# Hybrid block of attention, state-space branch and gated feed-forward with norms

A Trainium2 kernel in Tile, and a series of changes to it. Each change is traced through the code, then its result is given.

The kernel streams 1024-column weight units through four `raw` buffers, and `prep` splits each into a high part on ScalarE and a low residue on VectorE, five units ahead of its use. TensorE accumulates three products per weight block (high by high, high by low, low by high) in PSUM tiles named `acc`, and `evac` finishes each block except `dn3`, which the code after the unit loop finishes. Side work runs in generators (`g_norm1`, `g_ssm`, `g_attn`, `g_act`, `g_norm2`, `g_pre`) that `step_gens` advances at most once per unit, after that unit's matmuls and before its evacuation. `g_ssm` is a filler: after five unconditional steps in the opening loop, it advances only while an estimated VectorE backlog over TensorE is at most `SLACK`. Each tile takes its slot at its first write, and dependencies between reads and writes follow the order in which the code issues them.

## The inputs

The reference program's inputs, by name, type and shape:

~~~text
x: float32 [1, 256, 2048]
attn_norm_g: float32 [1, 2048]
w_in: float32 [1, 2048, 5888]
b_in: float32 [1, 5888]
attn_sinks: float32 [1, 16]
ssm_a_re: float32 [1, 32, 64]
ssm_a_im: float32 [1, 32, 64]
ssm_log_dt: float32 [1, 32]
ssm_b_re: float32 [1, 32, 64, 16]
ssm_b_im: float32 [1, 32, 64, 16]
ssm_c_re: float32 [1, 32, 16, 64]
ssm_c_im: float32 [1, 32, 16, 64]
ssm_d: float32 [1, 512]
w_glu: float32 [1, 512, 1024]
b_glu: float32 [1, 1024]
w_branch_attn: float32 [1, 1024, 2048]
w_branch_ssm: float32 [1, 512, 2048]
w_out: float32 [1, 2048, 2048]
ffn_norm_g: float32 [1, 2048]
w_up: float32 [1, 2048, 11264]
conv_w: float32 [1, 3, 5632]
conv_b: float32 [1, 5632]
w_down: float32 [1, 5632, 2048]
final_norm_g: float32 [2048]
~~~

## The kernel

This version passes the check below.

~~~python
import math
from contextlib import ExitStack
import concourse.bass as bass
import concourse.tile as tile
from concourse import mybir
from concourse._compat import with_exitstack
F32 = mybir.dt.float32
F32R = mybir.dt.float32r
I32 = mybir.dt.int32
AF = mybir.ActivationFunctionType
ALU = mybir.AluOpType
AX = mybir.AxisListType
P = 128
T = 256
NK = 16
D_MODEL = 2048
D_FF = 5632
NFF = D_FF // P
EPS = 1e-6
NJ = 16
LOOK = 5
TAIL = 3
WARM = 12
UNIT_NS = 2621.0
SLACK = 9000.0
G_COLS = {"ag": (0, 16), "fg": (16, 16), "fin": (32, 16)}
P_COLS = {}
_o = 0
for _n, _w in (("are", 16), ("aim", 16), ("ldt", 16), ("bin", 46), ("bglu", 8), ("d", 4), ("cb", 44), ("cw", 132),
               ("sink", 16)):
    P_COLS[_n] = (_o, _w)
    _o += _w
NPAR = _o
SLOPES = [2.0 ** (-8.0 * (h + 1) / 16.0) for h in range(16)]
LOG2E = 1.4426950408889634
MAGIC = 1.5 * 2.0 ** 23
def _pieces(v, n, bits):
    out = []
    for _ in range(n - 1):
        e = math.floor(math.log2(abs(v)))
        q = 2.0 ** (e - bits + 1)
        p = math.floor(v / q) * q
        out.append(p)
        v -= p
    out.append(v)
    return out
TWO_PI = _pieces(2.0 * math.pi, 5, 9)
LN2 = _pieces(math.log(2.0), 2, 14)
def _blocks():
    out = [("q0", NK, 4), ("kv", NK, 2), ("u", NK, 4), ("q1", NK, 4)]
    out += [(f"ga{c}", NK, 4) for c in range(4)]
    out += [(f"gs{c}", NK, 4) for c in range(4)]
    out += [(f"A{c}", 8, 4) for c in range(3)]
    out += [("glu0", 4, 4), ("glu1", 4, 4), ("A3", 8, 4)]
    out += [(f"S{c}", 4, 4) for c in range(4)]
    out += [(f"o{c}", NK, 4) for c in range(4)]
    out += [(f"up{c}", NK, 4) for c in range(22)]
    out += [(f"dn{c}", NFF, 4) for c in range(4)]
    return out
class Tally:
    ns = 0.0
def _free(ap):
    n = 1
    for d in ap.shape[1:]:
        n *= d
    return n
def dve_ns(name, a, k):
    o = k["out"] if "out" in k else a[0]
    n = _free(a[1]) if name == "tensor_reduce" else _free(o)
    rate = {"reciprocal": 6.3, "tensor_scalar": 0.53, "tensor_copy": 0.53, "memset": 0.3}.get(name, 1.042)
    return 70.0 + rate * n + (70.0 if n < 300 else 0.0)
def pe_ns(name, a, k):
    n = _free(a[0])
    return 2.5 + n * 0.4167 * (4 if name == "matmul" and a[1].dtype == F32 else 1)
class Counted:
    def __init__(self, engine, tally, cost):
        self._e, self._t, self._c = engine, tally, cost
    def __getattr__(self, name):
        fn = getattr(self._e, name)
        def call(*a, **k):
            self._t.ns += self._c(name, a, k)
            return fn(*a, **k)
        return call
@with_exitstack
def hybrid_block_kernel(
    ctx: ExitStack,
    tc: tile.TileContext,
    xT: bass.AP,
    wst: bass.AP,
    gpar: bass.AP,
    par: bass.AP,
    cst: bass.AP,
    ssmb: bass.AP,
    ssmc: bass.AP,
    out: bass.AP,
):
    nc = tc.nc
    load_v, load_pe = Tally(), Tally()
    V, S, PE = Counted(nc.vector, load_v, dve_ns), nc.scalar, Counted(nc.tensor, load_pe, pe_ns)
    base = ctx.enter_context(tc.tile_pool(name="base", bufs=1))
    strm = ctx.enter_context(tc.tile_pool(name="strm", bufs=1))
    accp = ctx.enter_context(tc.tile_pool(name="accp", bufs=2, space=bass.MemoryType.PSUM))
    axp = ctx.enter_context(tc.tile_pool(name="axp", bufs=1, space=bass.MemoryType.PSUM))
    ctx.enter_context(tc.manual_schedule())
    def open_pool(name):
        cm = tc.tile_pool(name=name, bufs=1)
        return cm, cm.__enter__()
    def close_pool(cm):
        cm.__exit__(None, None, None)
    gp = base.tile([P, 48], F32, tag="gp", name="gp")
    pr = base.tile([P, NPAR], F32, tag="pr", name="pr")
    eps = base.tile([P, 1], F32, tag="eps", name="eps")
    ones = base.tile([P, P], F32, tag="ones", name="ones")
    ident = base.tile([P, P], F32, tag="ident", name="ident")
    rs = base.tile([P, T], F32, tag="rs", name="rs1")
    hb = base.tile([P, 40], F32, tag="hb", name="hb")
    Ah = base.tile([P, NK, T], F32R, tag="Ah", name="xgh")
    Al = base.tile([P, NK, T], F32R, tag="Al", name="xgl")
    mid_cm, mid = open_pool("mid")
    X = mid.tile([P, NK, T], F32, tag="tS", name="x_in")
    ath = mid.tile([P, 8, T], F32R, tag="ath", name="ath")
    atl = mid.tile([P, 8, T], F32R, tag="atl", name="atl")
    p1_cm, p1 = open_pool("p1")
    cs = p1.tile([P, 384], F32, tag="cs", name="cs")
    bT = p1.tile([P, 4, 2, P], F32, tag="bT", name="bT")
    cT = p1.tile([P, 2, NJ, 32], F32, tag="cT", name="cT")
    uY = p1.tile([P, 4, T], F32, tag="uY", name="uY")
    kvT = p1.tile([P, 2, T], F32, tag="kvT", name="kvT")
    vtok = p1.tile([P, 2, P], F32, tag="vtok", name="vtok")
    dist = cs
    def G(name, i):
        o = G_COLS[name][0]
        return gp[:, o + i : o + i + 1]
    def pcol(name, i=0, n=1):
        o = P_COLS[name][0]
        return pr[:, o + i : o + i + n]
    blocks = _blocks()
    units = []
    for name, K, m in blocks:
        kw = 1024 // (m * P)
        for k0 in range(0, K, kw):
            units.append((name, K, m, k0, kw))
    NU = len(units)
    raws = {}
    def load(u, parts=1):
        if u >= NU:
            return
        raws[u] = strm.tile([P, 1024], F32, tag="raw", name=f"raw{u}", bufs=4)
        n = 1024 // parts
        for i in range(parts):
            nc.sync.dma_start(raws[u][:, i * n : (i + 1) * n], wst[u, :, i * n : (i + 1) * n])
    prepped = {}
    def prep(i, parts=1):
        if i >= NU:
            return
        raw = raws.pop(i)
        hi = strm.tile([P, 1024], F32R, tag="whi", name=f"whi{i}", bufs=LOOK)
        lo = strm.tile([P, 1024], F32R, tag="wlo", name=f"wlo{i}", bufs=LOOK)
        n = 1024 // parts
        for j in range(parts):
            sl = slice(j * n, (j + 1) * n)
            S.copy(hi[:, sl], raw[:, sl])
            V.tensor_tensor(lo[:, sl], raw[:, sl], hi[:, sl].bitcast(F32), op=ALU.subtract)
        prepped[i] = (hi, lo)
        if i >= 4:
            load(i + 4)
    def split(dh, dl, src):
        S.copy(dh, src)
        V.tensor_tensor(dl, src, dh.bitcast(F32), op=ALU.subtract)
    def bc(ap, n):
        return ap.unsqueeze(1).to_broadcast([P, n, ap.shape[-1]])
    def xg(k, gname):
        S.activation(Ah[:, k], X[:, k], AF.Identity, scale=G(gname, k))
        V.scalar_tensor_tensor(out=Al[:, k], in0=X[:, k], scalar=G(gname, k), in1=Ah[:, k].bitcast(F32),
                               op0=ALU.mult, op1=ALU.subtract)
    def rstd(ss, nm, v, y):
        S.activation(v, ss, AF.Identity, bias=eps, scale=1.0 / D_MODEL)
        S.activation(y, v, AF.Sqrt)
        V.reciprocal(y, y)
        V.tensor_tensor(nm, y, y, op=ALU.mult)
        V.scalar_tensor_tensor(out=nm, in0=nm, scalar=-0.5, in1=v, op0=ALU.mult, op1=ALU.mult)
        V.scalar_tensor_tensor(out=y, in0=nm, scalar=1.5, in1=y, op0=ALU.add, op1=ALU.mult)
    def fold(sq):
        V.tensor_tensor(sq[:, 0:2], sq[:, 0:2], sq[:, 2:4], op=ALU.add)
        V.tensor_tensor(sq[:, 0], sq[:, 0], sq[:, 1], op=ALU.add)
    V.memset(ones, 1.0)
    V.memset(eps, EPS)
    S.activation(hb[:, 0:1], eps, AF.Identity)
    nc.sync.dma_start(gp, gpar)
    nc.sync.dma_start(X[:, 0:1], xT[:, 0:1])
    load(0, 2)
    nc.sync.dma_start(X[:, 1:2], xT[:, 1:2])
    nc.sync.dma_start(pr[:, 0:48], par[:, 0:48])
    for i in range(1, 4):
        nc.sync.dma_start(X[:, 2 * i : 2 * i + 2], xT[:, 2 * i : 2 * i + 2])
        load(i)
    warm = axp.tile([P, P], F32, tag="at", name="warm", bufs=2)
    for i in range(WARM):
        PE.matmul(warm, ones, ones, start=True, stop=True)
    st = {}
    bq8 = base.tile([P, 8], F32, tag="bq8", name="bq8")
    def ev_u(acc):
        V.tensor_tensor(uY, acc, bc(rs, 4), op=ALU.mult)
        for i in range(4):
            S.activation(uY[:, i], uY[:, i], AF.Identity, bias=pcol("bin", i))
    def ev_kv(acc):
        V.tensor_tensor(kvT, acc, bc(rs, 2), op=ALU.mult)
        for i in range(2):
            S.activation(kvT[:, i], kvT[:, i], AF.Identity, bias=pcol("bin", 4 + i))
    def ev_q(b, acc):
        if b == 0:
            st["qT"] = p1.tile([P, 8, T], F32, tag="qT", name="qT")
        qT = st["qT"]
        d = qT[:, 4 * b : 4 * b + 4]
        V.scalar_tensor_tensor(out=d, in0=acc, scalar=0.125, in1=bc(rs, 4), op0=ALU.mult, op1=ALU.mult)
        for i in range(4 * b, 4 * b + 4):
            S.activation(qT[:, i], qT[:, i], AF.Identity, bias=bq8[:, i : i + 1])
    def ev_gate(dst, b, off, acc):
        d = dst[:, 4 * b : 4 * b + 4]
        V.tensor_tensor(d, acc, bc(rs, 4), op=ALU.mult)
        for i in range(4 * b, 4 * b + 4):
            S.activation(dst[:, i], dst[:, i], AF.Tanh, bias=hb[:, off + i : off + i + 1], scale=0.5)
    def g_norm1():
        sq = mid.tile([P, 2, 4, T], F32, tag="tA", name="sq1")
        v = p1.tile([P, 2], F32, tag="sv1", name="sv1")
        y = p1.tile([P, 2], F32, tag="sy1", name="sy1")
        t2 = p1.tile([P, 2], F32, tag="st1", name="st1")
        dg = p1.tile([P, 2, P], F32, tag="ot", name="dg")
        S.activation(sq[:, 0], X[:, 0:4], AF.Square)
        for b in range(1, 4):
            S.activation(sq[:, 1], X[:, 4 * b : 4 * b + 4], AF.Square)
            V.tensor_tensor(sq[:, 0], sq[:, 0], sq[:, 1], op=ALU.add)
            if b < 3:
                yield 1
        fold(sq[:, 0])
        yield 2
        ss = axp.tile([P, 2], F32, tag="at", name="ssn1", bufs=2)
        for h in range(2):
            PE.matmul(ss[:, h : h + 1], sq[:, 0, 0, h * P : (h + 1) * P], ones[:, 0:1], start=True, stop=True)
        yield 1
        rstd(ss, t2, v, y)
        for h in range(2):
            V.tensor_scalar(dg[:, h], ident, y[:, h : h + 1], None, op0=ALU.mult)
        V.tensor_scalar(hb[:, 0:32], pcol("bin", 14, 32), 0.5, None, op0=ALU.mult)
        V.tensor_scalar(hb[:, 32:40], pcol("bglu", 0, 8), 0.5, None, op0=ALU.mult)
        V.tensor_scalar(bq8, pcol("bin", 6, 8), 0.125, None, op0=ALU.mult)
        yield 2
        ps = axp.tile([P, 2, P], F32, tag="at", name="rsb", bufs=2)
        for h in range(2):
            PE.matmul(ps[:, h], ones, dg[:, h], start=True, stop=True)
        yield 1
        S.copy(rs, ps.rearrange("p h t -> p (h t)"))
    def g_ssm():
        sp = p1.tile([P, 22, NJ], F32, tag="sp", name="sp")
        ki = p1.tile([P, NJ], I32, tag="ki", name="ki")
        E128 = p1.tile([P, 3, NJ], F32, tag="E128", name="E128")
        def t(i):
            return sp[:, i]
        def tt(o, a, b, op):
            V.tensor_tensor(o, a, b, op=op)
        def ts(o, a, s1, op0, s2=None, op1=None):
            if s2 is None:
                V.tensor_scalar(o, a, s1, None, op0=op0)
            else:
                V.tensor_scalar(o, a, s1, s2, op0=op0, op1=op1)
        def stt(o, a, s, b, op0, op1):
            V.scalar_tensor_tensor(out=o, in0=a, scalar=s, in1=b, op0=op0, op1=op1)
        def expo(dst, src, w0):
            xc, kf, r, q = t(w0), t(w0 + 1), t(w0 + 2), t(w0 + 3)
            yield ts(xc, src, -87.0, ALU.max, 88.0, ALU.min)
            yield ts(kf, xc, LOG2E, ALU.mult, MAGIC, ALU.add)
            yield ts(kf, kf, MAGIC, ALU.subtract)
            yield stt(r, kf, -LN2[0], xc, ALU.mult, ALU.add)
            yield stt(r, kf, -LN2[1], r, ALU.mult, ALU.add)
            yield ts(q, r, 1.0 / 5040.0, ALU.mult)
            for c in (1.0 / 720.0, 1.0 / 120.0, 1.0 / 24.0, 1.0 / 6.0, 0.5, 1.0):
                yield stt(q, q, c, r, ALU.add, ALU.mult)
            yield ts(ki, kf, 127.0, ALU.add, 2.0 ** 23, ALU.mult)
            yield stt(dst, q, 1.0, ki.bitcast(F32), ALU.add, ALU.mult)
        def angle():
            yield tt(th, aim, dt, ALU.mult)
            yield ts(n, th, 1.0 / (2.0 * math.pi), ALU.mult, MAGIC, ALU.add)
            yield ts(n, n, MAGIC, ALU.subtract)
            yield stt(r, n, -TWO_PI[0], th, ALU.mult, ALU.add)
            for pc in TWO_PI[1:]:
                yield stt(r, n, -pc, r, ALU.mult, ALU.add)
            yield ts(r, r, -3.1415925, ALU.max, 3.1415925, ALU.min)
        def recip_den():
            yield tt(t1, are, are, ALU.mult)
            yield tt(t2, aim, aim, ALU.mult)
            yield tt(t1, t1, t2, ALU.add)
            yield V.reciprocal(den, t1)
        def together(a, b, group):
            k = 0
            live = [a, b]
            while live:
                for c in list(live):
                    try:
                        next(c)
                    except StopIteration:
                        live.remove(c)
                k += 1
                if k % group == 0:
                    yield 1
        are, aim, ldt = pcol("are", 0, NJ), pcol("aim", 0, NJ), pcol("ldt", 0, NJ)
        dt, mag, th, n, r, sn, cn, sh, abr, abi, zr, zi, t1, t2, t3, t4, den, ar = [t(i) for i in range(18)]
        yield from together(expo(dt, ldt, 18), recip_den(), 5)
        tt(ar, are, dt, ALU.mult)
        yield from together(angle(), expo(mag, ar, 18), 5)
        S.activation(sn, r, AF.Sin)
        S.activation(sh, r, AF.Sin, scale=0.5)
        yield 1
        tt(abi, mag, sn, ALU.mult)
        tt(cn, sh, sh, ALU.mult)
        ts(cn, cn, -2.0, ALU.mult, 1.0, ALU.add)
        tt(t3, abi, are, ALU.mult)
        tt(abr, mag, cn, ALU.mult)
        tt(t2, abi, aim, ALU.mult)
        ts(abr, abr, 1.0, ALU.subtract)
        tt(t4, abr, aim, ALU.mult)
        tt(t1, abr, are, ALU.mult)
        tt(t3, t3, t4, ALU.subtract)
        tt(t1, t1, t2, ALU.add)
        tt(zi, t3, den, ALU.mult)
        tt(zr, t1, den, ALU.mult)
        yield 1
        E = base.tile([P, 2, NJ, P], F32, tag="X", name="E")
        V.memset(E[:, 0, :, 0:1], 1.0)
        V.memset(E[:, 1, :, 0:1], 0.0)
        V.tensor_copy(E[:, 0, :, 1:2], cn.unsqueeze(2))
        V.tensor_copy(E[:, 1, :, 1:2], sn.unsqueeze(2))
        L = 1
        while L < P:
            cnt = L if L < 64 else 63
            jn = min(NJ, 256 // L) if L < 64 else 2
            for j0 in range(0, NJ, jn):
                js = slice(j0, j0 + jn)
                a = p1.tile([P, 2, jn, cnt], F32, tag="T1", name=f"ea{L}_{j0}", bufs=2)
                b = p1.tile([P, 2, jn, cnt], F32, tag="T2", name=f"eb{L}_{j0}", bufs=2)
                lr = E[:, 0:1, js, L : L + 1].to_broadcast([P, 2, jn, cnt])
                li = E[:, 1:2, js, L : L + 1].to_broadcast([P, 2, jn, cnt])
                src = E[:, :, js, 1 : cnt + 1]
                if L == 64:
                    for j in range(jn):
                        S.activation(a[:, :, j], src[:, :, j], AF.Identity, scale=E[:, 0, j0 + j, L : L + 1])
                        S.activation(b[:, :, j], src[:, :, j], AF.Identity, scale=E[:, 1, j0 + j, L : L + 1])
                    yield 1
                else:
                    tt(a, src, lr, ALU.mult)
                    tt(b, src, li, ALU.mult)
                tt(E[:, 0, js, L + 1 : L + 1 + cnt], a[:, 0], b[:, 1], ALU.subtract)
                tt(E[:, 1, js, L + 1 : L + 1 + cnt], a[:, 1], b[:, 0], ALU.add)
                if L >= 8:
                    yield 1
            L *= 2
        er, ei = E[:, 0, :, 64], E[:, 1, :, 64]
        tt(t1, er, er, ALU.mult)
        tt(t2, ei, ei, ALU.mult)
        tt(E128[:, 0], t1, t2, ALU.subtract)
        tt(t1, er, ei, ALU.mult)
        ts(E128[:, 1], t1, 2.0, ALU.mult)
        ts(E128[:, 2], t1, -2.0, ALU.mult)
        yield 1
        while "consts" not in st:
            yield 1
        def z3(a):
            return a.unsqueeze(2).to_broadcast([P, NJ, 32])
        wa = p1.tile([P, NJ, 32], F32, tag="T1", name="cwa", bufs=2)
        wb = p1.tile([P, NJ, 32], F32, tag="T2", name="cwb", bufs=2)
        tt(wa, cT[:, 0], z3(zi), ALU.mult)
        tt(wb, cT[:, 1], z3(zi), ALU.mult)
        tt(cT[:, 0], cT[:, 0], z3(zr), ALU.mult)
        tt(cT[:, 1], cT[:, 1], z3(zr), ALU.mult)
        tt(cT[:, 0], cT[:, 0], wb, ALU.subtract)
        stt(cT[:, 1], cT[:, 1], -1.0, wa, ALU.mult, ALU.subtract)
        yield 1
        def bE(ri, j):
            return E[:, ri, j].unsqueeze(1).unsqueeze(1).to_broadcast([P, 2, 2, P])
        def pq_mm(j):
            c, i = j // 4, j % 4
            rows = slice(32 * i, 32 * i + 32)
            pq = axp.tile([P, 2, 2, P], F32, tag="pq", name=f"pq{j}")
            for ri in range(2):
                PE.matmul(pq[:, ri], bT[rows, c, ri], uY[rows, c], start=True, stop=True,
                          tile_position=(32 * i, 0))
            return pq
        while "u" not in st:
            yield 1
        pq = pq_mm(0)
        yield 1
        yps = {}
        def y_mm(j, x):
            c, i = j // 4, j % 4
            if i == 0:
                yps[c] = axp.tile([P, T], F32, tag="yp", name=f"yp{c}")
            o = yps[c][32 * i : 32 * i + 32]
            PE.matmul(o, cT[:, 0, j], x[:, 0], start=True, stop=False, tile_position=(0, 32 * i))
            PE.matmul(o, cT[:, 1, j], x[:, 1], start=False, stop=True, tile_position=(0, 32 * i))
        def y_ev(c):
            stt(uY[:, c], uY[:, c], pcol("d", c), yps[c], ALU.mult, ALU.add)
        x = None
        for j in range(NJ):
            a = p1.tile([P, 2, 2, P], F32, tag="T1", name=f"va{j}", bufs=2)
            b = p1.tile([P, 2, 2, P], F32, tag="T2", name=f"vb{j}", bufs=2)
            tt(a, pq, bE(0, j), ALU.mult)
            tt(b, pq, bE(1, j), ALU.mult)
            tt(a[:, 0], a[:, 0], b[:, 1], ALU.add)
            tt(a[:, 1], a[:, 1], b[:, 0], ALU.subtract)
            yield 1
            if j:
                y_mm(j - 1, x)
            Z = p1.tile([P, 2, 2, P], F32, tag="Z", name=f"z{j}", bufs=2)
            ini = p1.tile([P, 4], F32, tag="ini", name=f"ini{j}", bufs=2)
            mb = mag[:, j : j + 1].to_broadcast([P, P])
            for ri in range(2):
                V.tensor_tensor_scan(Z[:, ri, 0], mb, a[:, ri, 0], 0.0, op0=ALU.mult, op1=ALU.add)
            ts(ini[:, 2:4], Z[:, :, 0, 127], E128[:, 0, j : j + 1], ALU.mult)
            stt(ini[:, 0:1], Z[:, 1, 0, 127:128], E128[:, 2, j : j + 1], ini[:, 2:3], ALU.mult, ALU.add)
            stt(ini[:, 1:2], Z[:, 0, 0, 127:128], E128[:, 1, j : j + 1], ini[:, 3:4], ALU.mult, ALU.add)
            for ri in range(2):
                V.tensor_tensor_scan(Z[:, ri, 1], mb, a[:, ri, 1], ini[:, ri : ri + 1], op0=ALU.mult, op1=ALU.add)
            yield 1
            if j + 1 < NJ:
                pq = pq_mm(j + 1)
            x = p1.tile([P, 2, 2, P], F32, tag="T1", name=f"xa{j}", bufs=2)
            b = p1.tile([P, 2, 2, P], F32, tag="T2", name=f"xb{j}", bufs=2)
            tt(x, Z, bE(0, j), ALU.mult)
            tt(b, Z, bE(1, j), ALU.mult)
            tt(x[:, 0], x[:, 0], b[:, 1], ALU.subtract)
            tt(x[:, 1], x[:, 1], b[:, 0], ALU.add)
            if j % 4 == 0 and j:
                y_ev(j // 4 - 1)
            yield 2
        yield 1
        y_mm(NJ - 1, x)
        yield 1
        y_ev(3)
        st["ssm_done"] = True
    def g_attn():
        qT = st["qT"]
        nsink = p1.tile([P, 16], F32, tag="nsink", name="nsink")
        V.tensor_scalar(nsink, pcol("sink", 0, 16), -1.0, None, op0=ALU.mult)
        vp = axp.tile([P, 2, P], F32, tag="at", name="vp", bufs=2)
        for n in range(2):
            PE.transpose(vp[:, n], kvT[:, 1, n * P : (n + 1) * P], ident)
        yield 1
        S.copy(vtok, vp)
        for i in range(8):
            Sc = p1.tile([P, 2, 3, P], F32, tag="Sc", name=f"sc{i}")
            sps = []
            for h in range(2):
                rows = slice(64 * h, 64 * h + 64)
                ps = axp.tile([P, 3, P], F32, tag="at", name=f"sp{i}_{h}", bufs=2)
                PE.matmul(ps[:, 0], qT[rows, i, 0:P], kvT[rows, 0, 0:P], start=True, stop=True,
                          tile_position=(64 * h, 0))
                PE.matmul(ps[:, 1:3], qT[rows, i, P:T], kvT[rows, 0, 0:T], start=True, stop=True,
                          tile_position=(64 * h, 0))
                sps.append(ps)
            yield 1
            n6 = p1.tile([P, 2, 3], F32, tag="n6", name=f"n6_{i}", bufs=2)
            nm = p1.tile([P, 2, 2], F32, tag="nm", name=f"nm{i}", bufs=2)
            sm = p1.tile([P, 2, 2], F32, tag="sm", name=f"sm{i}", bufs=2)
            es = p1.tile([P, 2, 2], F32, tag="es", name=f"es{i}", bufs=2)
            nsb = nsink[:, 2 * i : 2 * i + 2].unsqueeze(2).to_broadcast([P, 2, 2])
            for h in range(2):
                V.scalar_tensor_tensor(out=Sc[:, h], in0=dist.rearrange("p (s k) -> p s k", s=3),
                                       scalar=-SLOPES[i + 8 * h], in1=sps[h], op0=ALU.mult, op1=ALU.add)
            V.tensor_reduce(n6, Sc, AX.X, ALU.max, negate=True)
            V.tensor_tensor(n6[:, :, 1:2], n6[:, :, 1:2], n6[:, :, 2:3], op=ALU.min)
            V.tensor_tensor(nm, n6[:, :, 0:2], nsb, op=ALU.min)
            V.tensor_tensor(es, nm, nsb, op=ALU.subtract)
            yield 1
            for h in range(2):
                S.activation(Sc[:, h, 0], Sc[:, h, 0], AF.Exp, bias=nm[:, h, 0:1], accum_out=sm[:, h, 0:1])
                S.activation(Sc[:, h, 1:3], Sc[:, h, 1:3], AF.Exp, bias=nm[:, h, 1:2], accum_out=sm[:, h, 1:2])
            S.activation(es, es, AF.Exp)
            yield 2
            V.tensor_tensor(sm, sm, es, op=ALU.add)
            V.reciprocal(sm, sm)
            PT = p1.tile([P, 2, 3, P], F32, tag="PT", name=f"pt{i}")
            for h in range(2):
                pp = axp.tile([P, 3, P], F32, tag="at", name=f"pp{i}_{h}", bufs=2)
                for s in range(3):
                    PE.transpose(pp[:, s], Sc[:, h, s], ident)
                S.copy(PT[:, h], pp)
            yield 1
            ov = axp.tile([P, 2, 2, 64], F32, tag="at", name=f"ov{i}", bufs=2)
            for h in range(2):
                cols = slice(64 * h, 64 * h + 64)
                PE.matmul(ov[:, 0, h], PT[:, h, 0], vtok[:, 0, cols], start=(h == 0), stop=True,
                          skip_group_check=True)
                PE.matmul(ov[:, 1, h], PT[:, h, 1], vtok[:, 0, cols], start=False, stop=False,
                          skip_group_check=True)
                PE.matmul(ov[:, 1, h], PT[:, h, 2], vtok[:, 1, cols], start=False, stop=True,
                          skip_group_check=True)
            ot = p1.tile([P, 2, 2, 64], F32, tag="ot", name=f"ot{i}")
            for n in range(2):
                for h in range(2):
                    S.activation(ot[:, n, h], ov[:, n, h], AF.Identity, scale=sm[:, h, n : n + 1])
            yield 1
            op = axp.tile([P, T], F32, tag="at", name=f"op{i}", bufs=2)
            for n in range(2):
                PE.transpose(op[:, n * P : (n + 1) * P], ot[:, n].rearrange("p h d -> p (h d)"), ident)
            yield 1
            at = p1.tile([P, T], F32, tag="at", name=f"at{i}")
            S.copy(at, op)
            split(ath[:, i], atl[:, i], at)
            yield 1
        st["attn_done"] = True
    def g_act():
        while not ("ssm_done" in st and "attn_done" in st):
            yield 1
        st["sy"] = base.tile([P, 4, 4, T], F32R, tag="X", name="sy")
        S.activation(uY, uY, AF.Gelu)
        split(st["sy"][:, 0], st["sy"][:, 1], uY)
    def g_norm2():
        sq = st["sq"]
        fold(sq)
        yield 3
        pn = axp.tile([P, 2], F32, tag="at", name="ssn2", bufs=2)
        for h in range(2):
            PE.matmul(pn[:, h : h + 1], sq[:, 0, h * P : (h + 1) * P], ones[:, 0:1], start=True, stop=True)
        yield 1
        n2 = mid.tile([P, 3, 2], F32, tag="ath", name="n2")
        dg = mid.tile([P, 2, P], F32, tag="atl", name="dg2")
        rstd(pn, n2[:, 0], n2[:, 1], n2[:, 2])
        for h in range(2):
            V.tensor_scalar(dg[:, h], ident, n2[:, 2, h : h + 1], None, op0=ALU.mult)
        yield 2
        ps = axp.tile([P, 2, P], F32, tag="at", name="rsb2", bufs=2)
        for h in range(2):
            PE.matmul(ps[:, h], ones, dg[:, h], start=True, stop=True)
        st["rs2"] = base.tile([P, T], F32, tag="rs", name="rs2")
        yield 1
        S.copy(st["rs2"], ps.rearrange("p h t -> p (h t)"))
        close_pool(st["p2cm"])
        close_pool(mid_cm)
        st["ffncm"], fp = open_pool("ffn")
        st["ffn"] = fp
        st["Hh"] = fp.tile([P, NFF, T], F32R, tag="Hh", name="Hh")
        st["Hl"] = fp.tile([P, NFF, T], F32R, tag="Hl", name="Hl")
        st["gb"] = []
        for i in range(2):
            g = fp.tile([P, 2, T + 2], F32, tag=f"gb{i}", name=f"gb{i}")
            V.memset(g[:, :, 0:2], 0.0)
            st["gb"].append(g)
    gens = []
    clock = {"dve": 0.0}
    def spawn(g, wait=0, filler=False):
        gens.append([wait, g, filler])
    def step_gens():
        for e in list(gens):
            if e[0] > 1:
                e[0] -= 1
                continue
            if e[2] and clock["dve"] + load_v.ns > load_pe.ns + SLACK:
                continue
            try:
                e[0] = next(e[1])
                while e[0] == 0:
                    e[0] = next(e[1])
            except StopIteration:
                gens.remove(e)
    def ev_A(b, acc):
        d = st["tA"][:, 4 * b : 4 * b + 4]
        V.scalar_tensor_tensor(out=d, in0=d, scalar=1.0, in1=acc, op0=ALU.add, op1=ALU.mult)
    def ev_S(b, acc):
        d, e = st["tS"][:, 4 * b : 4 * b + 4], st["tA"][:, 4 * b : 4 * b + 4]
        V.scalar_tensor_tensor(out=d, in0=d, scalar=1.0, in1=acc, op0=ALU.add, op1=ALU.mult)
        V.tensor_tensor(e, e, d, op=ALU.add)
        split(st["mh"][:, 4 * b : 4 * b + 4], st["ml"][:, 4 * b : 4 * b + 4], e)
    def ev_glu(b, acc):
        y = st["p2"].tile([P, 2, T], F32, tag="gy", name=f"gy{b}")
        g = st["p2"].tile([P, 2, T], F32, tag="gg", name=f"gg{b}")
        for i in range(2):
            S.activation(g[:, i], acc[:, 2 + i], AF.Tanh, bias=hb[:, 32 + 4 * b + 2 + i : 32 + 4 * b + 3 + i], scale=0.5)
        for i in range(2):
            S.activation(y[:, i], acc[:, i], AF.Identity, bias=hb[:, 32 + 4 * b + i : 32 + 4 * b + 1 + i], scale=0.5)
        V.scalar_tensor_tensor(out=y, in0=g, scalar=1.0, in1=y, op0=ALU.add, op1=ALU.mult)
        split(st["sy"][:, 2, 2 * b : 2 * b + 2], st["sy"][:, 3, 2 * b : 2 * b + 2], y)
    def squares(src, b):
        if b == 0:
            S.activation(st["sq"], src, AF.Square)
        else:
            s2 = st["sq2"]
            S.activation(s2, src, AF.Square)
            V.tensor_tensor(st["sq"], st["sq"], s2, op=ALU.add)
    def ev_o(b, acc):
        Xr = st["X"]
        d = Xr[:, 4 * b : 4 * b + 4]
        V.scalar_tensor_tensor(out=d, in0=acc, scalar=0.5, in1=d, op0=ALU.mult, op1=ALU.add)
        for k in range(4 * b, 4 * b + 4):
            S.activation(st["Ah"][:, k], Xr[:, k], AF.Identity, scale=G("fg", k))
            V.scalar_tensor_tensor(out=st["Al"][:, k], in0=Xr[:, k], scalar=G("fg", k),
                                   in1=st["Ah"][:, k].bitcast(F32), op0=ALU.mult, op1=ALU.subtract)
        squares(d, b)
    def ev_up(j, acc):
        rs2, fp = st["rs2"], st["ffn"]
        g = st["gb"][j % 2]
        y = fp.tile([P, 2, T], F32, tag="cy", name=f"cy{j}", bufs=2)
        v = fp.tile([P, 2, T], F32, tag="cv", name=f"cv{j}", bufs=1)
        V.tensor_tensor(g[:, :, 2 : T + 2], acc[:, 2:4], bc(rs2, 2), op=ALU.mult)
        V.tensor_tensor(v, acc[:, 0:2], bc(rs2, 2), op=ALU.mult)
        for i in range(2):
            c = 2 * j + i
            S.activation(y[:, i], g[:, i, 2 : T + 2], AF.Identity, bias=pcol("cb", c), scale=pcol("cw", 3 * c + 2))
            for tap in (1, 0):
                V.scalar_tensor_tensor(out=y[:, i], in0=g[:, i, tap : T + tap], scalar=pcol("cw", 3 * c + tap),
                                       in1=y[:, i], op0=ALU.mult, op1=ALU.add)
        S.activation(y, y, AF.Gelu)
        V.tensor_tensor(v, v, y, op=ALU.mult)
        split(st["Hh"][:, 2 * j : 2 * j + 2], st["Hl"][:, 2 * j : 2 * j + 2], v)
    def ev_dn(b, acc):
        d = st["X"][:, 4 * b : 4 * b + 4]
        V.tensor_tensor(d, d, acc, op=ALU.add)
        squares(d, b)
        for k in range(4 * b, 4 * b + 4):
            S.activation(st["xo"][:, k], st["X"][:, k], AF.Identity, scale=G("fin", k))
    ssm = g_ssm()
    st["tS"] = st["tA"] = None
    for i in range(LOOK):
        xg(2 * i, "ag")
        if i:
            xg(2 * i + 1, "ag")
        prep(i, 4 if i == 0 else 1)
        if i < 4:
            load(i + 4)
        if i == 0:
            xg(1, "ag")
        next(ssm)
        if i < 4:
            nc.sync.dma_start(X[:, 2 * i + 8 : 2 * i + 10], xT[:, 2 * i + 8 : 2 * i + 10])
    nc.sync.dma_start(pr[:, 48:], par[:, 48:])
    nc.sync.dma_start(ident, cst[:, 0:P])
    spawn(g_norm1(), 2)
    spawn(ssm, 1, True)
    spawn(g_act(), 60)
    def evac(name, acc):
        if name == "u":
            ev_u(acc)
            st["u"] = True
        elif name == "kv":
            ev_kv(acc)
            spawn(g_attn(), 2)
        elif name[0] == "q":
            ev_q(int(name[1]), acc)
        elif name[:2] == "ga":
            if st["tA"] is None:
                st["tA"] = mid.tile([P, NK, T], F32, tag="tA", name="tA")
            ev_gate(st["tA"], int(name[2]), 0, acc)
        elif name[:2] == "gs":
            if st["tS"] is None:
                st["tS"] = mid.tile([P, NK, T], F32, tag="tS", name="tS")
            ev_gate(st["tS"], int(name[2]), 16, acc)
        elif name[0] == "A":
            ev_A(int(name[1]), acc)
        elif name[0] == "S":
            ev_S(int(name[1]), acc)
        elif name[:3] == "glu":
            ev_glu(int(name[3]), acc)
        elif name[0] == "o":
            ev_o(int(name[1]), acc)
        elif name[:2] == "up":
            ev_up(int(name[2:]), acc)
        elif name[:2] == "dn":
            ev_dn(int(name[2]), acc)
    def begin(name):
        if name == "glu0":
            assert not gens
            close_pool(p1_cm)
            st["p2cm"], st["p2"] = open_pool("p2")
            p2 = st["p2"]
            st["mh"] = p2.tile([P, NK, T], F32R, tag="mh", name="mh")
            st["ml"] = p2.tile([P, NK, T], F32R, tag="ml", name="ml")
        elif name == "o0":
            st["X"] = base.tile([P, NK, T], F32, tag="X", name="xres")
            nc.gpsimd.dma_start(st["X"], xT)
            st["Ah"] = base.tile([P, NK, T], F32R, tag="Ah", name="x2h")
            st["Al"] = base.tile([P, NK, T], F32R, tag="Al", name="x2l")
            A2 = mid.tile([P, 2, 4, T], F32, tag="tA", name="sqA")
            st["sq"], st["sq2"] = A2[:, 0], A2[:, 1]
        elif name == "dn0":
            st["xo"] = base.tile([P, NK, T], F32, tag="Ah", name="xo")
            A2 = base.tile([P, 2, 4, T], F32, tag="Al", name="sqB")
            st["sq"], st["sq2"] = A2[:, 0], A2[:, 1]
    def mover(name):
        if name[0] == "A":
            return ath, atl
        if name[:3] == "glu":
            return st["sy"][:, 0], st["sy"][:, 1]
        if name[0] == "S":
            return st["sy"][:, 2], st["sy"][:, 3]
        if name[0] == "o":
            return st["mh"], st["ml"]
        if name[:2] == "up":
            return st["Ah"], st["Al"]
        if name[:2] == "dn":
            return st["Hh"], st["Hl"]
        return Ah, Al
    def g_pre():
        fold(st["sq"])
        d = base.tile([P, 1], F32, tag="dmy", name="dmy")
        S.activation(d, eps, AF.Sqrt)
        yield 1
    acc = None
    tail, deferred = [], []
    for i, (name, K, m, k0, kw) in enumerate(units):
        if k0 == 0:
            begin(name)
            assert name != "A0" or "attn_done" in st
            acc = accp.tile([P, m, T], F32, tag="acc", name=f"acc_{name}")
        mh, ml = mover(name)
        hi, lo = prepped.pop(i)
        hi = hi.rearrange("p (k m c) -> p k m c", k=kw, m=m)
        lo = lo.rearrange("p (k m c) -> p k m c", k=kw, m=m)
        if name == "dn3" and i >= NU - TAIL:
            tail.append((k0, hi, lo))
            prep(i + LOOK)
            continue
        for kk in range(kw):
            k = k0 + kk
            for c in range(m):
                o = acc[:, c]
                first = k == 0 and c % 2 == 0
                last = k == K - 1
                PE.matmul(o, hi[:, kk, c], mh[:, k], start=first, stop=False, skip_group_check=True)
                PE.matmul(o, hi[:, kk, c], ml[:, k], start=False, stop=False, skip_group_check=True)
                PE.matmul(o, lo[:, kk, c], mh[:, k], start=False, stop=last, skip_group_check=True)
        if i + LOOK < 8:
            xg(2 * (i + LOOK), "ag")
            xg(2 * (i + LOOK) + 1, "ag")
        if i == 4:
            nc.sync.dma_start(cs, cst[:, P:512])
            nc.sync.dma_start(bT, ssmb)
            nc.sync.dma_start(cT, ssmc)
            st["consts"] = True
        clock["dve"] = max(clock["dve"], load_pe.ns - 2 * UNIT_NS - load_v.ns)
        step_gens()
        prep(i + LOOK)
        for d in list(deferred):
            if i >= d[0]:
                deferred.remove(d)
                evac(*d[1:])
        if k0 + kw == K:
            if name == "q0":
                deferred.append((i + 3, name, acc))
            else:
                evac(name, acc)
            if name == "o3":
                spawn(g_norm2(), 1)
            if name == "dn2":
                spawn(g_pre(), 2)
    Hh, Hl, Xr, xo, sq = st["Hh"], st["Hl"], st["X"], st["xo"], st["sq"]
    n3 = st["ffn"].tile([P, 3, 2], F32, tag="cy", name="n3", bufs=2)
    dg = st["ffn"].tile([P, 2, P], F32, tag="cv", name="dg3")
    s3 = st["sq2"]
    def half(h):
        return slice(h * P, (h + 1) * P)
    def products(h, c):
        for k0, hi, lo in tail:
            for kk in range(2):
                k = k0 + kk
                o = acc[:, c, half(h)]
                PE.matmul(o, hi[:, kk, c], Hh[:, k, half(h)], start=False, stop=False, skip_group_check=True)
                PE.matmul(o, hi[:, kk, c], Hl[:, k, half(h)], start=False, stop=False, skip_group_check=True)
                PE.matmul(o, lo[:, kk, c], Hh[:, k, half(h)], start=False, stop=k == NFF - 1, skip_group_check=True)
        d = Xr[:, 12 + c, half(h)]
        V.tensor_tensor(d, d, acc[:, c, half(h)], op=ALU.add)
        S.activation(s3[:, c, half(h)], d, AF.Square)
    def sums(h):
        ps = axp.tile([P, 1], F32, tag="at", name=f"ss3_{h}", bufs=2)
        PE.matmul(ps, sq[:, 0, half(h)], ones[:, 0:1], start=True, stop=False)
        for c in range(4):
            PE.matmul(ps, s3[:, c, half(h)], ones[:, 0:1], start=False, stop=c == 3)
        rstd(ps, n3[:, 0, h : h + 1], n3[:, 1, h : h + 1], n3[:, 2, h : h + 1])
        V.tensor_scalar(dg[:, h], ident, n3[:, 2, h : h + 1], None, op0=ALU.mult)
        for c in range(4):
            S.activation(xo[:, 12 + c, half(h)], Xr[:, 12 + c, half(h)], AF.Identity, scale=G("fin", 12 + c))
    def finish(h):
        ps = axp.tile([P, P], F32, tag="at", name=f"rsb3_{h}", bufs=2)
        PE.matmul(ps, ones, dg[:, h], start=True, stop=True)
        for c in range(0, NK, 4):
            o = xo[:, c : c + 4, half(h)]
            V.tensor_tensor(o, o, bc(ps, 4), op=ALU.mult)
            nc.sync.dma_start(out[:, c : c + 4, half(h)], o)
    order = (0, 2, 1, 3)
    for c in order:
        products(0, c)
    for n, c in enumerate(order):
        products(1, c)
        if n == 0:
            sums(0)
        if n == 2:
            finish(0)
    sums(1)
    finish(1)
    close_pool(st["ffncm"])
def _layout(inp):
    import numpy as np
    f = {k: np.asarray(v) for k, v in inp.items()}
    f = {k: (v[0] if k not in ("x", "final_norm_g") else v) for k, v in f.items()}
    w_in = f["w_in"]
    heads = np.concatenate([np.r_[i * 64 : i * 64 + 64, (i + 8) * 64 : (i + 8) * 64 + 64] for i in range(8)])
    q, kv, u = w_in[:, :1024], w_in[:, 1024:1280], w_in[:, 1280:1792]
    ga, gs = w_in[:, 1792:3840], w_in[:, 3840:5888]
    q = q[:, heads]
    glu, wa, wsm, wo = f["w_glu"], f["w_branch_attn"][heads], f["w_branch_ssm"], f["w_out"]
    up, dn = f["w_up"], f["w_down"]
    def chunks(w):
        K, n = w.shape
        kc = 1024 // n
        w = w.reshape(K // P // kc, kc, P, n)
        return w.transpose(0, 2, 1, 3).reshape(K // P // kc, P, 1024)
    def col(w, b):
        return chunks(w[:, 512 * b : 512 * b + 512])
    parts = [col(q, 0), chunks(kv), chunks(u), col(q, 1)]
    parts += [col(ga, b) for b in range(4)] + [col(gs, b) for b in range(4)]
    parts += [col(wa, b) for b in range(3)]
    for b in range(2):
        parts.append(chunks(np.concatenate([glu[:, 256 * b : 256 * b + 256], glu[:, 512 + 256 * b : 768 + 256 * b]], 1)))
    parts += [col(wa, 3)] + [col(wsm, b) for b in range(4)] + [col(wo, b) for b in range(4)]
    for j in range(22):
        parts.append(chunks(np.concatenate([up[:, 256 * j : 256 * j + 256],
                                            up[:, D_FF + 256 * j : D_FF + 256 * j + 256]], 1)))
    parts += [col(dn, b) for b in range(4)]
    wst = np.concatenate(parts, 0)
    def cols(v):
        return v.reshape(-1, P).T
    gpar = np.concatenate([cols(f["attn_norm_g"]), cols(f["ffn_norm_g"]), cols(f["final_norm_g"])], 1)
    b = f["b_in"]
    bi = np.concatenate([b[1280:1792], b[1024:1280], b[:1024][heads], b[1792:]])
    bg = cols(f["b_glu"])[:, [0, 1, 4, 5, 2, 3, 6, 7]]
    def gp(a):
        return a.reshape(NJ, 2, 64).transpose(1, 2, 0).reshape(P, NJ)
    ldt = np.repeat(f["ssm_log_dt"][:, None], 64, 1)
    order = np.array([[i, i + 8] for i in range(8)]).reshape(-1)
    par = np.concatenate([
        gp(f["ssm_a_re"]), gp(f["ssm_a_im"]), gp(ldt), cols(bi), bg, cols(f["ssm_d"]), cols(f["conv_b"]),
        f["conv_w"].reshape(3, NFF, P).transpose(2, 1, 0).reshape(P, 3 * NFF),
        np.broadcast_to(f["attn_sinks"][order], (P, 16)),
    ], 1)
    qi = np.arange(P)[:, None]
    ki = np.arange(P)[None, :]
    cur = np.where(ki <= qi, qi - ki, 1e32)
    prev = np.where(ki > qi, qi + P - ki, 1e32)
    cst = np.concatenate([np.eye(P), cur, prev, cur], 1).astype(np.float32)
    ssmb = np.zeros((4, 2, 16, 4, 2, 2, 64), np.float32)
    for ri, n in enumerate(("ssm_b_re", "ssm_b_im")):
        bb = f[n].reshape(4, 4, 2, 64, 16)
        for g2 in range(2):
            ssmb[:, g2, :, :, ri, g2, :] = bb[:, :, g2].transpose(1, 3, 0, 2)
    ssmb = ssmb.reshape(P, 4, 2, P)
    ssmc = np.zeros((2, 64, 2, NJ, 2, 16), np.float32)
    for ri, n in enumerate(("ssm_c_re", "ssm_c_im")):
        cc = f[n].reshape(NJ, 2, 16, 64)
        for g2 in range(2):
            ssmc[g2, :, ri, :, g2, :] = cc[:, g2].transpose(2, 0, 1)
    ssmc = ssmc.reshape(P, 2, NJ, 32)
    xT = f["x"][0].T.reshape(NK, P, T).transpose(1, 0, 2)
    return {"xT": xT, "wst": wst, "gpar": gpar, "par": par, "cst": cst, "ssmb": ssmb, "ssmc": ssmc}
def kernel(**inputs):
    import numpy as _np
    import concourse.bacc as _bacc
    import concourse.tile as _tile
    from concourse import mybir as _mybir
    from concourse.bass_utils import run_bass_kernel_spmd as _run
    nc = _bacc.Bacc("TRN2", target_bir_lowering=False, num_devices=1)
    arrays, args = {}, []
    for name, a in _layout(inputs).items():
        a = _np.ascontiguousarray(a)
        arrays[f"in_{name}_dram"] = a
        args.append(nc.dram_tensor(f"in_{name}_dram", a.shape, _mybir.dt.from_np(a.dtype), kind="ExternalInput").ap())
    args.append(nc.dram_tensor("out_0_dram", (P, NK, T), _mybir.dt.float32, kind="ExternalOutput").ap())
    with _tile.TileContext(nc) as tc:
        hybrid_block_kernel(tc, *args)
    r = _run(nc, [arrays], core_ids=[0])
    got = r.results[0]["out_0_dram"]
    return _np.ascontiguousarray(got.transpose(1, 0, 2).reshape(D_MODEL, T).T).reshape(1, T, D_MODEL)
~~~

## The check

Each version is built for the chip and then run in the instruction-level simulator with its race detector on. The run must end, and the outputs must be finite and agree with the reference within bounds. A version can fail by a data race (a PSUM bank conflict among them), a semaphore race, a deadlock, NaN or inf, wrong values, a read of memory that it has not written, or a refusal by the build. The simulator fills memory that was never written with NaN and refuses most reads of bytes that still belong to an earlier tile. Tile gives a tile its slot at its first write; tiles of one tag take their slots in the order in which the code first writes them, while other ready work may be reordered; a deadlock over slots is found when the kernel is built.

## Change 1, to the kernel above

~~~diff
--- before.py
+++ after.py
@@ -244,6 +244,9 @@
         V.tensor_scalar(hb[:, 0:32], pcol("bin", 14, 32), 0.5, None, op0=ALU.mult)
         V.tensor_scalar(hb[:, 32:40], pcol("bglu", 0, 8), 0.5, None, op0=ALU.mult)
         V.tensor_scalar(bq8, pcol("bin", 6, 8), 0.125, None, op0=ALU.mult)
+        yield 1
+        for h in range(2):
+            S.activation(dg[:, h], ident, AF.Identity, scale=y[:, h : h + 1])
         yield 2
         ps = axp.tile([P, 2, P], F32, tag="at", name="rsb", bufs=2)
         for h in range(2):
@@ -632,7 +635,7 @@
             nc.sync.dma_start(X[:, 2 * i + 8 : 2 * i + 10], xT[:, 2 * i + 8 : 2 * i + 10])
     nc.sync.dma_start(pr[:, 48:], par[:, 48:])
     nc.sync.dma_start(ident, cst[:, 0:P])
-    spawn(g_norm1(), 2)
+    spawn(g_norm1(), 3)
     spawn(ssm, 1, True)
     spawn(g_act(), 60)
     def evac(name, acc):
@@ -743,7 +746,7 @@
                 evac(*d[1:])
         if k0 + kw == K:
             if name == "q0":
-                deferred.append((i + 3, name, acc))
+                deferred.append((i + 2, name, acc))
             else:
                 evac(name, acc)
             if name == "o3":
~~~

The change adds ScalarE writes of `dg` from `ident` and `y` after a new `yield 1` in `g_norm1`, keeps the VectorE writes, starts `g_norm1` one step later and evacuates `q0` one unit earlier. Two things are to be checked: whether `g_norm1` writes `rs` before the deferred `ev_q` reads it, and whether both writes of `dg` are complete before the `rsb` matmuls read it.

`spawn(g_norm1(), 3)` lets two calls of `step_gens` pass, so the body starts at unit 2. The squares take units 2, 3 and 4, where `fold` is followed by `yield 2`. The `ssn1` matmuls come at unit 6, and `rstd`, `bq8` and the VectorE writes of `dg` at unit 7. After the new `yield 1` the ScalarE writes come at unit 8; `yield 2` puts the `rsb` matmuls at unit 10, and `S.copy(rs, ps.rearrange("p h t -> p (h t)"))` falls in unit 11.

`q0` has 16 / 2 = 8 units, 0 to 7, so `deferred.append((i + 2, name, acc))` stores 9. At unit 9 `ev_q` issues a `V.scalar_tensor_tensor` with `in1=bc(rs, 4)`. The first write of `rs` stands two units later in the code, so the tracked dependency makes that copy wait for the read, never the reverse.

Both writes of `dg`, at units 7 and 8, precede the matmuls of unit 10 and are ordered as tracked accesses. The fault is `rs`: `ev_q` multiplies by bytes that nothing has written, which would spoil `qT` on a chip too.

Verdict: it reads memory that it has not written, or goes out of bounds.

Result: the version read memory that it had not written, or went out of bounds.

~~~text
RuntimeError: Attempt to read data for sbuf tensor rs1_74 (id: 11) accessed memory that's uninitialized
~~~

## Change 2, to the kernel above

~~~diff
--- before.py
+++ after.py
@@ -22,7 +22,7 @@
 TAIL = 3
 WARM = 12
 UNIT_NS = 2621.0
-SLACK = 9000.0
+SLACK = 6300.0
 G_COLS = {"ag": (0, 16), "fg": (16, 16), "fin": (32, 16)}
 P_COLS = {}
 _o = 0
@@ -86,6 +86,7 @@
     ctx: ExitStack,
     tc: tile.TileContext,
     xT: bass.AP,
+    xn: bass.AP,
     wst: bass.AP,
     gpar: bass.AP,
     par: bass.AP,
@@ -162,8 +163,7 @@
             S.copy(hi[:, sl], raw[:, sl])
             V.tensor_tensor(lo[:, sl], raw[:, sl], hi[:, sl].bitcast(F32), op=ALU.subtract)
         prepped[i] = (hi, lo)
-        if i >= 4:
-            load(i + 4)
+        load(i + 4)
     def split(dh, dl, src):
         S.copy(dh, src)
         V.tensor_tensor(dl, src, dh.bitcast(F32), op=ALU.subtract)
@@ -187,13 +187,17 @@
     V.memset(eps, EPS)
     S.activation(hb[:, 0:1], eps, AF.Identity)
     nc.sync.dma_start(gp, gpar)
+    nc.sync.dma_start(pr[:, 0:48], par[:, 0:48])
     nc.sync.dma_start(X[:, 0:1], xT[:, 0:1])
     load(0, 2)
-    nc.sync.dma_start(X[:, 1:2], xT[:, 1:2])
-    nc.sync.dma_start(pr[:, 0:48], par[:, 0:48])
-    for i in range(1, 4):
-        nc.sync.dma_start(X[:, 2 * i : 2 * i + 2], xT[:, 2 * i : 2 * i + 2])
-        load(i)
+    nc.sync.dma_start(X[:, 1:4], xT[:, 1:4])
+    load(1)
+    nc.sync.dma_start(X[:, 4:8], xT[:, 4:8])
+    load(2)
+    nc.sync.dma_start(X[:, 8:12], xT[:, 8:12])
+    load(3)
+    nc.sync.dma_start(X[:, 12:16], xT[:, 12:16])
+    nc.sync.dma_start(pr[:, 48:], par[:, 48:])
     warm = axp.tile([P, P], F32, tag="at", name="warm", bufs=2)
     for i in range(WARM):
         PE.matmul(warm, ones, ones, start=True, stop=True)
@@ -221,29 +225,27 @@
         for i in range(4 * b, 4 * b + 4):
             S.activation(dst[:, i], dst[:, i], AF.Tanh, bias=hb[:, off + i : off + i + 1], scale=0.5)
     def g_norm1():
-        sq = mid.tile([P, 2, 4, T], F32, tag="tA", name="sq1")
+        s8 = p1.tile([P, 2, 4], F32, tag="s8", name="s8")
+        ss = p1.tile([P, 2], F32, tag="ss1", name="ss1")
         v = p1.tile([P, 2], F32, tag="sv1", name="sv1")
         y = p1.tile([P, 2], F32, tag="sy1", name="sy1")
         t2 = p1.tile([P, 2], F32, tag="st1", name="st1")
         dg = p1.tile([P, 2, P], F32, tag="ot", name="dg")
-        S.activation(sq[:, 0], X[:, 0:4], AF.Square)
-        for b in range(1, 4):
-            S.activation(sq[:, 1], X[:, 4 * b : 4 * b + 4], AF.Square)
-            V.tensor_tensor(sq[:, 0], sq[:, 0], sq[:, 1], op=ALU.add)
-            if b < 3:
-                yield 1
-        fold(sq[:, 0])
-        yield 2
-        ss = axp.tile([P, 2], F32, tag="at", name="ssn1", bufs=2)
         for h in range(2):
-            PE.matmul(ss[:, h : h + 1], sq[:, 0, 0, h * P : (h + 1) * P], ones[:, 0:1], start=True, stop=True)
+            for q in range(4):
+                xq = st["xt"][:, h, 512 * q : 512 * q + 512]
+                S.activation(xq, xq, AF.Square, accum_out=s8[:, h, q : q + 1])
+            yield 1
+        V.tensor_tensor(s8[:, :, 0:2], s8[:, :, 0:2], s8[:, :, 2:4], op=ALU.add)
+        V.tensor_tensor(ss, s8[:, :, 0], s8[:, :, 1], op=ALU.add)
         yield 1
         rstd(ss, t2, v, y)
-        for h in range(2):
-            V.tensor_scalar(dg[:, h], ident, y[:, h : h + 1], None, op0=ALU.mult)
         V.tensor_scalar(hb[:, 0:32], pcol("bin", 14, 32), 0.5, None, op0=ALU.mult)
         V.tensor_scalar(hb[:, 32:40], pcol("bglu", 0, 8), 0.5, None, op0=ALU.mult)
         V.tensor_scalar(bq8, pcol("bin", 6, 8), 0.125, None, op0=ALU.mult)
+        yield 1
+        for h in range(2):
+            S.activation(dg[:, h], ident, AF.Identity, scale=y[:, h : h + 1])
         yield 2
         ps = axp.tile([P, 2, P], F32, tag="at", name="rsb", bufs=2)
         for h in range(2):
@@ -618,21 +620,21 @@
             S.activation(st["xo"][:, k], st["X"][:, k], AF.Identity, scale=G("fin", k))
     ssm = g_ssm()
     st["tS"] = st["tA"] = None
+    st["xt"] = mid.tile([P, 2, D_MODEL], F32, tag="tA", name="xt")
     for i in range(LOOK):
         xg(2 * i, "ag")
         if i:
             xg(2 * i + 1, "ag")
         prep(i, 4 if i == 0 else 1)
-        if i < 4:
-            load(i + 4)
         if i == 0:
             xg(1, "ag")
         next(ssm)
-        if i < 4:
-            nc.sync.dma_start(X[:, 2 * i + 8 : 2 * i + 10], xT[:, 2 * i + 8 : 2 * i + 10])
-    nc.sync.dma_start(pr[:, 48:], par[:, 48:])
-    nc.sync.dma_start(ident, cst[:, 0:P])
-    spawn(g_norm1(), 2)
+        if i == 1:
+            nc.sync.dma_start(ident, cst[:, 0:P])
+            nc.sync.dma_start(cs, cst[:, P:512])
+        if i in (2, 3):
+            nc.sync.dma_start(st["xt"][:, i - 2], xn[i - 2])
+    spawn(g_norm1(), 3)
     spawn(ssm, 1, True)
     spawn(g_act(), 60)
     def evac(name, acc):
@@ -730,7 +732,6 @@
             xg(2 * (i + LOOK), "ag")
             xg(2 * (i + LOOK) + 1, "ag")
         if i == 4:
-            nc.sync.dma_start(cs, cst[:, P:512])
             nc.sync.dma_start(bT, ssmb)
             nc.sync.dma_start(cT, ssmc)
             st["consts"] = True
@@ -743,7 +744,7 @@
                 evac(*d[1:])
         if k0 + kw == K:
             if name == "q0":
-                deferred.append((i + 3, name, acc))
+                deferred.append((i + 2, name, acc))
             else:
                 evac(name, acc)
             if name == "o3":
@@ -857,7 +858,7 @@
             ssmc[g2, :, ri, :, g2, :] = cc[:, g2].transpose(2, 0, 1)
     ssmc = ssmc.reshape(P, 2, NJ, 32)
     xT = f["x"][0].T.reshape(NK, P, T).transpose(1, 0, 2)
-    return {"xT": xT, "wst": wst, "gpar": gpar, "par": par, "cst": cst, "ssmb": ssmb, "ssmc": ssmc}
+    return {"xT": xT, "xn": f["x"][0].reshape(2, P, D_MODEL), "wst": wst, "gpar": gpar, "par": par, "cst": cst, "ssmb": ssmb, "ssmc": ssmc}
 def kernel(**inputs):
     import numpy as _np
     import concourse.bacc as _bacc
~~~

The change computes the first norm from a token-major input `xn` loaded into `xt`, reorders the opening loads, starts `g_norm1` later, evacuates `q0` earlier and lowers `SLACK`. Two things are to be checked: whether `rs` is written before the deferred `ev_q` reads it, and whether the throttled `g_ssm` still finishes, and `g_act` after it, before `assert not gens` at `glu0`.

With a wait of 3, `g_norm1` squares the halves of `xt` at units 2 and 3, sums at 4, calls `rstd` and fills `bq8` at 5, writes `dg` at 6, multiplies at 8 and copies into `rs` at 9. `q0` ends at unit 7, so its deferral names unit 9. There `step_gens()` stands before the loop over `deferred`, so the copy is issued first and `ev_q` depends on it.

`g_ssm` makes 30 yields before its wait for `u`, five of them in the opening loop. Unskipped, it starts `j` = 0 at unit 26, spends 16 x 4 units and sets `ssm_done` at 92. `glu0` begins at unit 104, so 11 skips are affordable.

By the cost functions the backlog is 12104 ns at unit 0 and 6142 at unit 6. It exceeds 6300 at units 0 to 5, 10, 11, 14 and 16: ten skips. From unit 17 it stays below that, since four units of the `j` loop, with attention and evacuations, add about 6500 ns against 7650 earned after `prep`. `attn_done` is set at 78 and `ssm_done` at 102; `g_act`, later in `gens`, finishes in that same call, and `gens` is empty at 104.

Verdict: it passes the check.

Result: the version passed the check.

## Change 3, on top of change 2

~~~diff
--- before.py
+++ after.py
@@ -22,7 +22,7 @@
 TAIL = 3
 WARM = 12
 UNIT_NS = 2621.0
-SLACK = 6300.0
+SLACK = 9000.0
 G_COLS = {"ag": (0, 16), "fg": (16, 16), "fin": (32, 16)}
 P_COLS = {}
 _o = 0
@@ -732,6 +732,7 @@
             xg(2 * (i + LOOK), "ag")
             xg(2 * (i + LOOK) + 1, "ag")
         if i == 4:
+            nc.sync.dma_start(cs, cst[:, P:512])
             nc.sync.dma_start(bT, ssmb)
             nc.sync.dma_start(cT, ssmc)
             st["consts"] = True
~~~

The change restores `SLACK` to 9000.0 and issues a second transfer of `cst[:, P:512]` into `cs` at unit 4, after the one in the opening loop. Two things are to be checked: whether both writes of `cs` are ordered with each other and before the `dist` reads in `g_attn`, and whether `g_ssm`, paced by the new `SLACK`, and `g_act` finish before `assert not gens`.

The opening loop issues `nc.sync.dma_start(cs, cst[:, P:512])` at `i == 1`, and the new line issues it again at unit 4. The Trainium skill's page "DMA: Bandwidth & Descriptors" says that a shared queue does not order two DMAs; a wait on the first one's completion does. Both write the same tracked tile, so the second carries that wait. `g_attn`, spawned at unit 11 with a wait of 2, first reads `dist` at unit 15, after both writes in the code, and depends on them. The two transfers carry the same bytes.

`g_ssm` would set `ssm_done` at unit 92 if never skipped: 30 yields, five in the opening loop, `j` = 0 at unit 26, then 16 x 4 units and two more. `glu0` begins at 104, which leaves 11 skips. By the cost functions the backlog is 12104, 11434, 10764 and 9281 ns at units 0 to 3, 8084 at unit 4, and above 9000 again at 8, 10 and 12. Seven skips put `ssm_done` at 99. `attn_done` is set at 78, so `g_act` finishes at 99 in the same call and `gens` is empty.

Verdict: it passes the check.

Result: the version passed the check.
